# Hi/lo weight split extended to expert 1, and expert 0's down-projection split moved from ScalarE/GpSimd to GpSimd/VectorE

A Trainium2 kernel in raw Bass, reviewed for correctness before it was run.

## The reference

~~~python
import math
import jax, jax.numpy as jnp
from jax import lax
import numpy as np
D_MODEL = 1024
BATCH = 1
SEQ = 512
DEPTH = 2
CHUNK = 64
Q_BLOCK = 128
HEAD_DIM = 64
A_HEADS = 4
A_V_DIM = 2 * HEAD_DIM
B_HEADS = 8
B_KV_HEADS = 2
B_GROUP = B_HEADS // B_KV_HEADS
WINDOW = 128
W_CHUNKS = WINDOW // CHUNK
BAND = (W_CHUNKS + 1) * CHUNK
C_HEADS = 8
IDX_HEADS = 4
IDX_DIM = 32
TOPK_MAX = 256
NUM_BUCKETS = 32
MAX_DISTANCE = 1024
REL_HEADS = A_HEADS + B_HEADS + C_HEADS
N_BRANCH = 3
BRANCH_WIDTH = 512
N_GROUPS = 4
EXPERTS_PER_GROUP = 4
N_EXPERTS = N_GROUPS * EXPERTS_PER_GROUP
TOP_E = 2
EXPERT_FF = 256
EPS = 1e-6
NEG = -1e30
COL_SIZES = (A_HEADS * 2 * HEAD_DIM, A_HEADS * 2 * HEAD_DIM, A_HEADS * A_V_DIM,
             B_HEADS * HEAD_DIM, B_KV_HEADS * HEAD_DIM, B_KV_HEADS * HEAD_DIM,
             C_HEADS * HEAD_DIM, HEAD_DIM, HEAD_DIM,
             IDX_HEADS * IDX_DIM, IDX_DIM, IDX_HEADS)
IN_COLS = sum(COL_SIZES)
kernel_name = 'hybrid_chunk_causal_block'
def rms_norm(x, g):
    xf = x.astype(jnp.float32)
    y = xf * lax.rsqrt(jnp.mean(xf * xf, axis=-1, keepdims=True) + EPS)
    return (y * g.astype(jnp.float32)).astype(x.dtype)
def t5_bucket(rel):
    half = NUM_BUCKETS // 2
    max_exact = half // 2
    n = jnp.abs(rel)
    n_f = jnp.maximum(n, 1).astype(jnp.float32)
    large = max_exact + (jnp.log(n_f / max_exact) / math.log(MAX_DISTANCE / max_exact)
                         * (half - max_exact)).astype(jnp.int32)
    large = jnp.minimum(large, half - 1)
    return jnp.where(rel > 0, half, 0) + jnp.where(n < max_exact, n, large)
def band_chunks(t, n_chunks):
    tc = t.reshape(t.shape[0], n_chunks, CHUNK, *t.shape[2:])
    pad = [(0, 0), (W_CHUNKS, 0)] + [(0, 0)] * (tc.ndim - 2)
    tp = jnp.pad(tc, pad)
    return jnp.concatenate([tp[:, i:i + n_chunks] for i in range(W_CHUNKS + 1)], axis=2)
def diff_attention(q, k, v, bias_tab, q_g, k_g, lam_par, subln_g, lambda_init):
    bsz, seq = q.shape[0], q.shape[1]
    n_blocks = seq // Q_BLOCK
    q = rms_norm(q, q_g) * (HEAD_DIM ** -0.5)
    k = rms_norm(k, k_g)
    lp = lam_par.astype(jnp.float32)
    lam = jnp.exp(jnp.sum(lp[0] * lp[1])) - jnp.exp(jnp.sum(lp[2] * lp[3])) + lambda_init
    q_blocks = jnp.moveaxis(q.reshape(bsz, n_blocks, Q_BLOCK, A_HEADS, 2, HEAD_DIM), 1, 0)
    starts = jnp.arange(n_blocks, dtype=jnp.int32) * Q_BLOCK
    key_pos = jnp.arange(seq, dtype=jnp.int32)
    def one_block(args):
        qb, start = args
        q_pos = start + jnp.arange(Q_BLOCK, dtype=jnp.int32)
        bias = bias_tab[t5_bucket(key_pos[None, :] - q_pos[:, None])]
        allowed = (key_pos[None, :] // CHUNK) <= (q_pos[:, None] // CHUNK)
        s = jnp.einsum('bqhmd,bkhmd->bhmqk', qb, k).astype(jnp.float32)
        s = s + jnp.transpose(bias, (2, 0, 1)).astype(jnp.float32)[None, :, None]
        s = jnp.where(allowed, s, NEG)
        p = jax.nn.softmax(s, axis=-1)
        p = p[:, :, 0] - lam * p[:, :, 1]
        return jnp.einsum('bhqk,bkhe->bqhe', p.astype(v.dtype), v)
    out = lax.map(one_block, (q_blocks, starts))
    out = jnp.moveaxis(out, 0, 1).reshape(bsz, seq, A_HEADS, A_V_DIM)
    out = rms_norm(out, subln_g) * (1.0 - lambda_init)
    return out.reshape(bsz, seq, A_HEADS * A_V_DIM)
def sliding_sink_attention(q, k, v, bias_tab, q_g, k_g, sinks):
    bsz, seq = q.shape[0], q.shape[1]
    n_chunks = seq // CHUNK
    q = rms_norm(q, q_g) * (HEAD_DIM ** -0.5)
    k = rms_norm(k, k_g)
    q = q.reshape(bsz, n_chunks, CHUNK, B_KV_HEADS, B_GROUP, HEAD_DIM)
    k_band = band_chunks(k, n_chunks)
    v_band = band_chunks(v, n_chunks)
    k_off = jnp.arange(BAND, dtype=jnp.int32) - W_CHUNKS * CHUNK
    q_off = jnp.arange(CHUNK, dtype=jnp.int32)
    bias = bias_tab[t5_bucket(k_off[None, :] - q_off[:, None])]
    bias = jnp.transpose(bias.reshape(CHUNK, BAND, B_KV_HEADS, B_GROUP), (2, 3, 0, 1)).astype(jnp.float32)
    valid = (jnp.arange(n_chunks, dtype=jnp.int32)[:, None] * CHUNK + k_off[None, :]) >= 0
    s = jnp.einsum('bcqhgd,bckhd->bchgqk', q, k_band).astype(jnp.float32) + bias
    s = jnp.where(valid[None, :, None, None, None, :], s, NEG)
    sink = sinks.astype(jnp.float32).reshape(B_KV_HEADS, B_GROUP)[None, None, :, :, None, None]
    m = jnp.maximum(jnp.max(s, axis=-1, keepdims=True), sink)
    e = jnp.exp(s - m)
    p = e / (jnp.sum(e, axis=-1, keepdims=True) + jnp.exp(sink - m))
    out = jnp.einsum('bchgqk,bckhd->bcqhgd', p.astype(v.dtype), v_band)
    return out.reshape(bsz, seq, B_HEADS * HEAD_DIM)
def dsa_attention(q, k, v, q_idx, k_idx, w_idx, bias_tab, q_g, k_g):
    bsz, seq = q.shape[0], q.shape[1]
    n_blocks = seq // Q_BLOCK
    top_k = min(TOPK_MAX, seq // 4)
    q = rms_norm(q, q_g) * (HEAD_DIM ** -0.5)
    k = rms_norm(k, k_g)
    w_idx = w_idx.astype(jnp.float32) * (IDX_HEADS ** -0.5 * IDX_DIM ** -0.5)
    def blocks(t):
        return jnp.moveaxis(t.reshape(bsz, n_blocks, Q_BLOCK, *t.shape[2:]), 1, 0)
    starts = jnp.arange(n_blocks, dtype=jnp.int32) * Q_BLOCK
    key_chunk = jnp.arange(seq, dtype=jnp.int32) // CHUNK
    gather = jax.vmap(lambda table, idx: table[idx])
    def one_block(args):
        qb, qib, wib, start = args
        q_pos = start + jnp.arange(Q_BLOCK, dtype=jnp.int32)
        q_chunk = q_pos // CHUNK
        logits = jnp.einsum('bqhd,bkd->bqhk', qib, k_idx).astype(jnp.float32)
        score = jnp.einsum('bqhk,bqh->bqk', jax.nn.relu(logits), wib)
        score = jnp.where(key_chunk[None, None, :] <= q_chunk[None, :, None], score, NEG)
        _, sel = lax.top_k(score, top_k)
        k_sel = gather(k, sel)
        v_sel = gather(v, sel)
        bias = bias_tab[t5_bucket(sel - q_pos[None, :, None])]
        ok = (sel // CHUNK) <= q_chunk[None, :, None]
        s = jnp.einsum('bqhd,bqkd->bqhk', qb, k_sel).astype(jnp.float32)
        s = s + jnp.swapaxes(bias, -1, -2).astype(jnp.float32)
        s = jnp.where(ok[:, :, None, :], s, NEG)
        p = jax.nn.softmax(s, axis=-1)
        return jnp.einsum('bqhk,bqkd->bqhd', p.astype(v.dtype), v_sel)
    out = lax.map(one_block, (blocks(q), blocks(q_idx), blocks(w_idx), starts))
    return jnp.moveaxis(out, 0, 1).reshape(bsz, seq, C_HEADS * HEAD_DIM)
def hybrid_mixer(h, rel_bias, w_in, qk_g, lam_par, subln_g, sinks, w_branch, w_gate, b_gate, w_out, lambda_init):
    bsz, seq = h.shape[0], h.shape[1]
    proj = h @ w_in
    split_points = np.cumsum(COL_SIZES)[:-1].tolist()
    aq, ak, av, bq, bk, bv, cq, ck, cv, iq, ik, iw = jnp.split(proj, split_points, axis=-1)
    oa = diff_attention(aq.reshape(bsz, seq, A_HEADS, 2, HEAD_DIM),
                        ak.reshape(bsz, seq, A_HEADS, 2, HEAD_DIM),
                        av.reshape(bsz, seq, A_HEADS, A_V_DIM),
                        rel_bias[:, :A_HEADS], qk_g[0, 0], qk_g[0, 1], lam_par, subln_g, lambda_init)
    ob = sliding_sink_attention(bq.reshape(bsz, seq, B_HEADS, HEAD_DIM),
                                bk.reshape(bsz, seq, B_KV_HEADS, HEAD_DIM),
                                bv.reshape(bsz, seq, B_KV_HEADS, HEAD_DIM),
                                rel_bias[:, A_HEADS:A_HEADS + B_HEADS], qk_g[1, 0], qk_g[1, 1], sinks)
    oc = dsa_attention(cq.reshape(bsz, seq, C_HEADS, HEAD_DIM), ck, cv,
                       iq.reshape(bsz, seq, IDX_HEADS, IDX_DIM), ik, iw,
                       rel_bias[:, A_HEADS + B_HEADS:], qk_g[2, 0], qk_g[2, 1])
    branches = jnp.stack([oa, ob, oc], axis=2)
    y = jnp.einsum('bsnw,nwd->bsnd', branches, w_branch)
    gates = jax.nn.sigmoid(h @ w_gate + b_gate).reshape(bsz, seq, N_BRANCH, D_MODEL)
    return jnp.sum(gates * y, axis=2) @ w_out
def hier_moe(h, w_rg, b_rg, w_re, b_re, w_g, w_u, w_d):
    bsz, seq = h.shape[0], h.shape[1]
    g_logits = (h @ w_rg + b_rg).astype(jnp.float32)
    g_prob = jax.nn.softmax(g_logits, axis=-1)
    _, g_sel = lax.top_k(g_logits, 1)
    p_group = jnp.take_along_axis(g_prob, g_sel, axis=-1)
    e_logits = (h @ w_re + b_re).astype(jnp.float32).reshape(bsz, seq, N_GROUPS, EXPERTS_PER_GROUP)
    e_in_group = jnp.take_along_axis(e_logits, g_sel[..., None], axis=2)[:, :, 0]
    e_val, e_sel = lax.top_k(e_in_group, TOP_E)
    weights = jax.nn.softmax(e_val, axis=-1) * p_group
    expert_id = g_sel * EXPERTS_PER_GROUP + e_sel
    gate = jnp.sum(jax.nn.one_hot(expert_id, N_EXPERTS, dtype=jnp.float32) * weights[..., None], axis=2)
    hid = jax.nn.silu(jnp.einsum('bsd,edf->bsef', h, w_g)) * jnp.einsum('bsd,edf->bsef', h, w_u)
    hid = hid * gate[..., None].astype(hid.dtype)
    return jnp.einsum('bsef,efd->bsd', hid, w_d)
def setup_inputs(seed: int = 0) -> dict:
    key = jax.random.key(seed)
    ks = jax.random.split(key, 20)
    def nrm(k, shape, scale):
        return jax.random.normal(k, shape, jnp.float32) * scale
    return {
        'x': nrm(ks[0], (BATCH, SEQ, D_MODEL), 1.0),
        'rel_bias': nrm(ks[1], (NUM_BUCKETS, REL_HEADS), 0.5),
        'norm_mix_g': 1.0 + nrm(ks[2], (DEPTH, D_MODEL), 0.05),
        'w_in': nrm(ks[3], (DEPTH, D_MODEL, IN_COLS), D_MODEL ** -0.5),
        'qk_norm_g': 1.0 + nrm(ks[4], (DEPTH, N_BRANCH, 2, HEAD_DIM), 0.05),
        'diff_lambda': nrm(ks[5], (DEPTH, 4, HEAD_DIM), 0.1),
        'diff_subln_g': 1.0 + nrm(ks[6], (DEPTH, A_V_DIM), 0.05),
        'sinks': nrm(ks[7], (DEPTH, B_HEADS), 0.5),
        'w_branch': nrm(ks[8], (DEPTH, N_BRANCH, BRANCH_WIDTH, D_MODEL), BRANCH_WIDTH ** -0.5),
        'w_gate': nrm(ks[9], (DEPTH, D_MODEL, N_BRANCH * D_MODEL), D_MODEL ** -0.5),
        'b_gate': nrm(ks[10], (DEPTH, N_BRANCH * D_MODEL), 0.02),
        'w_out': nrm(ks[11], (DEPTH, D_MODEL, D_MODEL), D_MODEL ** -0.5),
        'norm_ffn_g': 1.0 + nrm(ks[12], (DEPTH, D_MODEL), 0.05),
        'w_router_group': nrm(ks[13], (DEPTH, D_MODEL, N_GROUPS), D_MODEL ** -0.5),
        'b_router_group': nrm(ks[14], (DEPTH, N_GROUPS), 0.01),
        'w_router_expert': nrm(ks[15], (DEPTH, D_MODEL, N_EXPERTS), D_MODEL ** -0.5),
        'b_router_expert': nrm(ks[16], (DEPTH, N_EXPERTS), 0.01),
        'w_ff_gate': nrm(ks[17], (DEPTH, N_EXPERTS, D_MODEL, EXPERT_FF), D_MODEL ** -0.5),
        'w_ff_up': nrm(ks[18], (DEPTH, N_EXPERTS, D_MODEL, EXPERT_FF), D_MODEL ** -0.5),
        'w_ff_down': nrm(ks[19], (DEPTH, N_EXPERTS, EXPERT_FF, D_MODEL), EXPERT_FF ** -0.5),
    }
def reference(x, rel_bias, norm_mix_g, w_in, qk_norm_g, diff_lambda, diff_subln_g, sinks,
              w_branch, w_gate, b_gate, w_out, norm_ffn_g, w_router_group, b_router_group,
              w_router_expert, b_router_expert, w_ff_gate, w_ff_up, w_ff_down):
    for l in range(DEPTH):
        lambda_init = 0.8 - 0.6 * math.exp(-0.3 * l)
        h = rms_norm(x, norm_mix_g[l])
        x = x + hybrid_mixer(h, rel_bias, w_in[l], qk_norm_g[l], diff_lambda[l], diff_subln_g[l],
                             sinks[l], w_branch[l], w_gate[l], b_gate[l], w_out[l], lambda_init)
        h = rms_norm(x, norm_ffn_g[l])
        x = x + hier_moe(h, w_router_group[l], b_router_group[l], w_router_expert[l], b_router_expert[l],
                         w_ff_gate[l], w_ff_up[l], w_ff_down[l])
    return x
_drawn_inputs = setup_inputs
def setup_inputs(seed=0):
    import zlib
    import numpy as np
    out = dict(_drawn_inputs(seed))
    spreads = {}
    factors = {'sinks': 8.0, 'b_gate': 2.763, 'b_router_group': 3.116, 'b_router_expert': 3.148}
    for name, (base, spread) in spreads.items():
        noise = np.random.default_rng([zlib.crc32(name.encode()), seed]).standard_normal(out[name].shape)
        drawn = base * np.exp(spread * noise) if base else spread * noise
        out[name] = __import__('jax').numpy.asarray(drawn.astype(out[name].dtype))
    for name, factor in factors.items():
        out[name] = (out[name] * factor).astype(out[name].dtype)
    return out
~~~

## The kernel before

This version passed the check below.

Parts that the change does not touch are left out, as marked.

~~~python
import itertools
import math
from contextlib import ExitStack
import numpy as np
import concourse.bass as bass
from concourse import mybir
F32 = mybir.dt.float32
F32R = mybir.dt.float32r
I32 = mybir.dt.int32
ALU = mybir.AluOpType
ACT = mybir.ActivationFunctionType
AX = mybir.AxisListType
P = 128
D_MODEL, SEQ, DEPTH = 1024, 512, 2
CHUNK, HD = 64, 64
A_HEADS, B_HEADS, B_KV, C_HEADS = 4, 8, 2, 8
IDX_HEADS, IDX_DIM = 4, 32
TOP_K = min(256, SEQ // 4)
N_BUCKETS, MAX_DIST = 32, 1024
REL_HEADS = A_HEADS + B_HEADS + C_HEADS
N_BRANCH, WIDTH = 3, 512
N_GROUPS, PER_GROUP = 4, 4
N_EXPERTS = N_GROUPS * PER_GROUP
FF = 256
EPS = 1e-6
NEG = -1e30
LOWEST = -3e38
TAKEN_BELOW = -2e38
TT = SEQ // P
KT = D_MODEL // P
RAW_SLOTS = 3
UNIT_KT = 2
SPAN = 640
CAPACITY = P
POW_AFTER = (5, 7, 10, 13)
ROUNDS_AT = {1: 8, 2: 10, 3: 2, 4: 12, 5: 10}
ROUND_SLOTS = (1, 2, 3, 5, 9, 13)
FIRST_STAIR = 6
SCALED_BETWEEN = 43
DENSE_ORDER = [("gate", 0, 0), ("gate", 0, 1), ("gate", 1, 0), ("gate", 1, 1), ("y", 0, 0), ("y", 0, 1),
               ("gate", 2, 0), ("y", 1, 0), ("y", 1, 1), ("gate", 2, 1), ("y", 2, 0), ("y", 2, 1)]
EARLY_Y2 = 8
SPLIT_SLOT = {0: 32, 1: 33, 2: 34, 4: 45, 5: 46}
MAX_OVER = 2 * SEQ // (CAPACITY + 1)
MORE = SEQ // CAPACITY - 1
SLOTS_OF_PART = ((0, 3, 6), (1, 4, 7), (2, 5, 8))
AHEAD = 3
ROW_RUN = 2
EXPERT_AT = [PER_GROUP * (e % N_GROUPS) + e // N_GROUPS for e in range(N_EXPERTS)]
PIECES = 3
FIRST_SPLIT, SPLIT_FROM = 2, 2
PIECE_ORDER = [(2, 2), (2, 0), (2, 1), (3, 0), (3, 1)]
for e in range(4, N_EXPERTS):
    PIECE_ORDER += [(e, 0), (e, 1), (e - 1, 2)]
PIECE_ORDER.append((N_EXPERTS - 1, 2))
def slot_of(e, part):
    return SLOTS_OF_PART[part][e % AHEAD]
def loaded(e, part):
    return (16 if part == 2 else 64) * (e // AHEAD + 1)
def copied(e):
    return e + 1 if SPLIT_FROM else min(e + 1, FIRST_SPLIT) + max(0, e - N_EXPERTS + 1)
def split_parts(e):
    return 2 * (e - FIRST_SPLIT + 1)
P_CHUNKS = [("I", 2816, 292), ("Aq", 0, 512), ("Ak", 512, 512), ("Bq", 1536, 512),
            ("Bkv", 2048, 256), ("Cq", 2304, 512), ("Av", 1024, 512)]
UNITS_K = KT // UNIT_KT
T_BLOCKS = {"I": 3, "Aq": 4, "Ak": 4, "Av": 0, "Bq": 4, "Bkv": 2, "Cq": 4}
ROW_MIX, ROW_FFN, ROW_BGATE, ROW_QK, ROW_SUBLN, N_ROWS = 0, 8, 16, 40, 46, 47
class Job:
    def __init__(self, g):
        self.g = g
        unit, self.i = divmod(g, TT)
        if unit < A_HEADS:
            self.name, self.u, self.pair = "A", unit, None
            self.heads = [unit]
        else:
            self.pair = unit - A_HEADS
            self.name = "B" if self.pair < B_HEADS // 2 else "C"
            self.u = self.pair % (B_HEADS // 2)
            first = A_HEADS + 2 * self.pair
            self.heads = [first, first + 1]
# ... lines 82 to 88 left out
N_JOBS = (A_HEADS + (B_HEADS + C_HEADS) // 2) * TT
JOBS = [Job(g) for g in range(N_JOBS)]
A_JOBS = A_HEADS * TT
SLOTS = N_JOBS + 3
ROWS_SCALED, ROWS_TURNED = 4, 5
def scored_together(g):
    return JOBS[g | 1].nk <= 2 * P
SCORED = list(itertools.accumulate(0 if scored_together(g) and g % 2 == 0 else 1 for g in range(N_JOBS)))
SCORED = [n + (scored_together(g) and g % 2 == 0) for g, n in enumerate(SCORED)]
# ... lines 98 to 108 left out
OUT_CHUNK = len(P_CHUNKS) + len(DENSE_ORDER)
N_CHUNKS = OUT_CHUNK + 2
P_FILLS = sum(T_BLOCKS.values())
# ... lines 112 to 139 left out
def hybrid_block(nc, x, rel_bias, norm_mix_g, w_in, qk_norm_g, diff_lambda, diff_subln_g, sinks, w_branch,
# ... lines 141 to 153 left out
    def sb(name, shape, dt=F32):
        return ctx.enter_context(nc.sbuf_tensor(name, shape, dt))
    def sem(name):
        return ctx.enter_context(nc.semaphore(name))
    with ctx:
        def low_twin(name, shape, dt):
            with nc.sbuf_tensor(name, shape, dt) as twin:
                return twin
        X_low = low_twin("X_low", [P, TT, D_MODEL], F32R)
        X = sb("X", [P, TT, D_MODEL])
# ... lines 164 to 166 left out
        raw = sb("raw", [P, RAW_SLOTS, UNIT_KT, 512])
        w_hi = sb("w_hi", [P, 2, UNIT_KT, 512], F32R)
        w_lo_raw = low_twin("w_lo_raw", [P, 2, UNIT_KT, 512], F32)
        w_lo = sb("w_lo", [P, 2, UNIT_KT, 512], F32R)
# ... lines 171 to 285 left out
        slots_low += [X_low[:, 0:2, :].rearrange("p a n -> p (a n)"), X_low[:, 2:4, :].rearrange("p a n -> p (a n)"),
                      w_lo[:, :, :, :].rearrange("p a k n -> p (a k n)")]
        def splits(e):
            return FIRST_SPLIT <= e < N_EXPERTS
        def first_native(e):
# ... lines 291 to 299 left out
        def gate_up_low(e, part):
            return tiles_of(slots_low[slot_of(e, part)])
        def down_rows(e):
            return slots_raw[slot_of(e, 2)].rearrange("p (k n) -> p k n", k=2)
        def down_low(e):
            return slots_low[slot_of(e, 2)].rearrange("p (k n) -> p k n", k=2)
        def arrived(e, part):
            return (down_in if part == 2 else gate_up_in)[e % AHEAD]
        def in_runs(src):
            return src.rearrange("a (j p k) n -> p (a j) (k n)", p=P, k=ROW_RUN)
        banks = [ctx.enter_context(nc.psum_tensor(f"bank{i}", [P, 512], F32)) for i in range(8)]
        G = banks[0:4]
        S = banks[4:6]
        T = banks[6:8]
        O = banks[7]
        turn_banks = (T[0], T[1], S[0], S[1])
        first_banks = (S[0], G[1], G[2], G[3])
        mid = nc.dram_tensor("residual_dram", (SEQ, D_MODEL), F32, kind="Internal").ap()
        rows_in = (x.rearrange("b t d -> (b t) d"), mid)
        rows_out = (mid, out.rearrange("b t d -> (b t) d"))
        toep = nc.dram_tensor("toeplitz_dram", (REL_HEADS, SPAN), F32, kind="Internal").ap()
        stair = nc.dram_tensor("staircase_dram", (REL_HEADS, P * (SPAN + 1)), F32, kind="Internal").ap()
        xn_dram = nc.dram_tensor("normed_dram", (SEQ, D_MODEL), F32, kind="Internal").ap()
# ... lines 323 to 498 left out
        def _(sp):
# ... lines 500 to 578 left out
            for l in range(DEPTH):
# ... lines 580 to 605 left out
                def load_piece(e, part):
# ... lines 607 to 613 left out
                    if part < 2:
                        for half, w in enumerate((w_ff_gate, w_ff_up)):
                            src = layer_of(w, l)[:, EXPERT_AT[e], part * 512:(part + 1) * 512, :]
                            sp.dma_start(gate_up_piece(e, part)[:, half].rearrange("p (j k) n -> p j (k n)", k=ROW_RUN),
                                         in_runs(src)).then_inc(arrived(e, part), 16)
                    else:
                        sp.dma_start(down_rows(e),
                                     layer_of(w_ff_down, l)[:, EXPERT_AT[e]].rearrange("a (k p) n -> p (a k) n", p=P)
                                     ).then_inc(arrived(e, part), 16)
                sp.wait_ge(g_free, 4 * OUT_CHUNK)
                sp.dma_start(ffn_gain, layer_of(norm_ffn_g, l).broadcast_to([P, D_MODEL])).then_inc(gain_in, 16)
# ... lines 625 to 646 left out
                def over_weights(i):
                    e = sp.value_load(over_expert[0:1, i:i + 1], min_val=0, max_val=N_EXPERTS - 1)
                    le = l * N_EXPERTS + e
                    for part in range(PIECES):
# ... lines 651 to 657 left out
                        if part < 2:
                            for half, w in enumerate((w_ff_gate, w_ff_up)):
                                src = w.rearrange("l e d f -> (l e) d f")[bass.ds(le, 1), part * 512:(part + 1) * 512, :]
                                sp.dma_start(gate_up_piece(at, part)[:, half].rearrange("p (j k) n -> p j (k n)", k=ROW_RUN),
                                             in_runs(src)).then_inc(arrived(at, part), 16)
                        else:
                            src = w_ff_down.rearrange("l e f d -> (l e) f d")[bass.ds(le, 1)]
                            sp.dma_start(down_rows(at),
                                         src.rearrange("a (k p) n -> p (a k) n", p=P)).then_inc(arrived(at, part), 16)
                over_blocks(sp, over_weights)
                if l < DEPTH - 1:
# ... lines 669 to 671 left out
                if l < DEPTH - 1:
                    for t in range(TT):
                        sp.dma_start(X[:, t, :], rows_out[l][t * P:(t + 1) * P, :]).then_inc(x_in[t], 16)
        @block.gpsimd
        def _(pool):
            nc.gpsimd.memset(o_rows[:, 1, 1, :], 1.0).then_inc(pre_half, 1)
            nc.gpsimd.memset(half_neg[:, :], -0.5).then_inc(pre_half, 1)
            def pow_step(dst, src, n):
                return nc.gpsimd.tensor_tensor(dst, src, half_neg[:, 0:n], ALU.pow)
            def split(n):
                w = P_CHUNKS[units[n][1]][2] if units[n][0] == "in" else 512
# ... lines 683 to 687 left out
                if n != UNITS_K:
                    nc.gpsimd.tensor_scalar(w_hi[:, two, :, 0:w], raw[:, slot, :, 0:w], 1.0, 0.0,
                                            ALU.mult, ALU.add).then_inc(split_hi, 1)
                    pool.wait_ge(split_hi, n + 1 if n < UNITS_K else n)
                for kk in range(UNIT_KT):
                    if n == UNITS_K:
                        pool.wait_ge(hi_by_left, kk + 1)
                    last = nc.gpsimd.tensor_tensor(w_lo[:, two, kk, 0:w], raw[:, slot, kk, 0:w],
                                                   w_hi[:, two, kk, 0:w].bitcast(F32), ALU.subtract)
                last.then_inc(split_done, 1)
            pool.wait_ge(pre_half, 2)
            for l in range(DEPTH):
# ... lines 700 to 712 left out
                def gain_step(t, c):
                    pool.wait_ge(g_free, 4 * (OUT_CHUNK + c) + t + 1)
                    cols = slice(c * 512, (c + 1) * 512)
                    in_order = lambda rows: rows.rearrange("p (a n k) -> p a k n", n=P, k=ROW_RUN)
                    nc.gpsimd.tensor_tensor(xn[:, t, cols].rearrange("p (a k n) -> p a k n", n=P, k=ROW_RUN),
                                            in_order(X[:, t, cols]), in_order(ffn_gain[:, cols]),
                                            ALU.mult).then_inc(x_gained, 1)
# ... lines 720 to 735 left out
                pow_step(row_rs[:, 1, :], row_ms[:, 1, :], TT).then_inc(rs_done, 1)
                gain_step(TT - 1, 1)
                pool.wait_ge(slots_known, 1)
                pool.wait_ge(xn_out, 16 * TT)
                def gather_tokens(e):
                    if e >= 2:
                        pool.wait_ge(et_turned, 2 * (e - 1))
                    if e < N_EXPERTS:
                        rows = slot_token[:, EXPERT_AT[e]:EXPERT_AT[e] + 1]
                    else:
                        pool.wait_ge(e_known, 1)
                        rows = over_slot[:, 0:1]
                    nc.gpsimd.indirect_dma_start(
                        out=gather_rows[:, e % 2, :], out_offset=None, in_=xn_dram,
                        in_offset=bass.IndirectOffsetOnAxis(ap=rows, axis=0),
                        bounds_check=SEQ - 1, oob_is_err=False).then_inc(gathered[l][e % 2], 16)
                def add_rows(e):
                    pool.wait_ge(y_left, e + 1)
                    pool.wait_ge(y_right, e + 1)
                    if e == 0:
                        pool.wait_ge(x_stored, 16 * TT)
                    if e >= N_GROUPS:
                        pool.wait_ge(y_out[l][e % 4], 16 * (e // 4))
                    rows = slot_token[:, EXPERT_AT[e]:EXPERT_AT[e] + 1]
                    nc.gpsimd.indirect_dma_start(
                        out=rows_out[l], out_offset=bass.IndirectOffsetOnAxis(ap=rows, axis=0),
                        in_=xn[:, e % 4, :], in_offset=None, bounds_check=SEQ - 1, oob_is_err=False,
                        compute_op=ALU.add).then_inc(y_out[l][e % 4], 16)
                def weights_lo(e):
                    rows = down_rows(e)
                    for c in range(1 if e else 2):
                        pool.wait_ge(down_hi, 2 * e + c + 1)
                        for f in range(2):
                            last = nc.gpsimd.tensor_tensor(down_low(e)[:, f, c * 512:(c + 1) * 512],
                                                           rows[:, f, c * 512:(c + 1) * 512],
                                                           w_hi[:, c, f, :].bitcast(F32), ALU.subtract)
                        last.then_inc(down_lo, 1)
                def rows_added(b):
                    return 16 * (N_EXPERTS // 4 + (b == (N_EXPERTS - 1) % 4))
                def add_last_rows():
                    e = N_EXPERTS - 1
                    half_rows = rows_out[l].rearrange("t (c n) -> (t c) n", c=2)
                    pool.wait_ge(y_out[l][e % 4], 16 * (e // 4))
                    for c, ready in enumerate((y_left, y_right)):
                        pool.wait_ge(ready, e + 1)
                        nc.gpsimd.indirect_dma_start(
                            out=half_rows, out_offset=bass.IndirectOffsetOnAxis(ap=half_token[:, c:c + 1], axis=0),
                            in_=xn[:, e % 4, c * 512:(c + 1) * 512], in_offset=None, bounds_check=2 * SEQ - 1,
                            oob_is_err=False, compute_op=ALU.add).then_inc(y_out[l][e % 4], 16)
                gather_tokens(0)
                gather_tokens(1)
                pool.wait_ge(halves_known, 2)
                weights_lo(0)
                gather_tokens(2)
                for e in range(N_EXPERTS):
                    if e + 3 <= N_EXPERTS:
                        gather_tokens(e + 3)
                    if 1 <= e < N_EXPERTS - 1:
                        weights_lo(e)
                    if l == DEPTH - 1 and e == N_EXPERTS - 1:
                        pool.drain()
                    if e >= 1:
                        add_rows(e - 1)
                add_last_rows()
                pool.wait_ge(over_known, 1)
                def over_rows(i):
                    if i:
                        if i == 1:
                            pool.wait_ge(et_turned, 2 * (N_EXPERTS + 1))
                        else:
                            pool.wait_ge(e_turned, 2 * (i - 1))
                        nc.gpsimd.indirect_dma_start(
                            out=gather_rows[:, 0, :], out_offset=None, in_=xn_dram,
                            in_offset=bass.IndirectOffsetOnAxis(ap=over_slot[:, i:i + 1], axis=0),
                            bounds_check=SEQ - 1, oob_is_err=False).then_inc(e_got[l], 16)
                    else:
                        for b in range(4):
                            pool.wait_ge(y_out[l][b], rows_added(b))
                    pool.wait_ge(e_rows, 2 * (i + 1))
                    nc.gpsimd.indirect_dma_start(
                        out=rows_out[l], out_offset=bass.IndirectOffsetOnAxis(ap=over_slot[:, i:i + 1], axis=0),
                        in_=xn[:, 0, :], in_offset=None, bounds_check=SEQ - 1, oob_is_err=False,
                        compute_op=ALU.add).then_inc(e_out[l], 16)
# ... lines 819 to 824 left out
        def _(pe):
# ... lines 826 to 879 left out
            def out_tail(first_unit):
                def unit_tile(u, t):
                    n = first_unit + u
                    pe.wait_ge(split_done, n + 1)
                    for kk in range(UNIT_KT):
                        kt = u * UNIT_KT + kk
                        last = three(G[t][:, :], hT_hi[:, kt, t * P:(t + 1) * P], hT_lo[:, kt, t * P:(t + 1) * P],
                                     w_hi[:, n % 2, kk, :], w_lo[:, n % 2, kk, :], kt == 0, kt == KT - 1)
                    return last
                for t in range(TT - 1):
# ... lines 890 to 899 left out
                rows_turned(1, 3)
                router_parts(1, 0, TT - 1).then_inc(logits_done, 1)
                router_parts(0, TT - 1, TT)
                router_parts(1, TT - 1, TT).then_inc(logits_done, 1)
            def rows_chunk(k, first_unit, width, lhs_hi, lhs_lo, between=None, n_units=UNITS_K):
                out_banks = banks[4:8] if k == OUT_CHUNK else G
# ... lines 906 to 1076 left out
            def gate_up(e):
# ... lines 1078 to 1083 left out
                for kt in range(KT):
                    part, kk = divmod(kt, 4)
                    if kk == 0:
                        pe.wait_ge(arrived(e, part), loaded(e, part))
                    rows = slice(kt * P, (kt + 1) * P)
                    if kt < first_native(e):
# ... lines 1090 to 1116 left out
            def down(e):
                pe.wait_ge(hidT_done, e + 1)
                if e == N_EXPERTS - 1:
                    pe.wait_ge(arrived(e, 2), loaded(e, 2))
                for c in range(2):
                    if e < N_EXPERTS - 1 and (c == 0 or e == 0):
                        pe.wait_ge(down_lo, e + 2 if e else c + 1)
                    elif e < N_EXPERTS - 1:
                        pe.wait_ge(down_lo_dve, e)
# ... lines 1126 to 1138 left out
            for l in range(DEPTH):
# ... lines 1140 to 1238 left out
                def over_block(i):
# ... lines 1240 to 1252 left out
                    for part in range(2):
                        pe.wait_ge(arrived(at, part), loaded(at, part))
                        for kk in range(4):
                            kt = 4 * part + kk
# ... lines 1257 to 1265 left out
                    pe.wait_ge(e_hidT, i + 1)
                    pe.wait_ge(arrived(at, 2), loaded(at, 2))
                    w = down_rows(at)
                    for c in range(2):
# ... lines 1270 to 1279 left out
        def _(act):
# ... lines 1281 to 1435 left out
            def et_out(e):
# ... lines 1437 to 1449 left out
                if native:
                    nc.scalar.activation(et[:, e % 2, 0:native], S[0][:, 0:native], ACT.Copy).then_inc(et_act, 1)
                if splits(e):
                    if native < 512:
                        nc.scalar.activation(et_hi[:, e % 2, native:512], S[0][:, native:512],
                                             ACT.Copy).then_inc(et_hi_done, 1)
                    act.wait_ge(et_turned, 2 * e + 2)
                    nc.scalar.activation(et_hi[:, e % 2, 512:1024], S[1][:, :], ACT.Copy).then_inc(et_hi_done, 1)
            def gate_up_hi(e, part):
                first = 0 if part else SPLIT_FROM
                act.wait_ge(arrived(e, part), loaded(e, part))
                nc.scalar.activation(high_of(e, part), gate_up_piece(e, part)[:, :, first:4, :], ACT.Copy).then_inc(gu_hi, 1)
            def weights_hi(e):
                act.wait_ge(arrived(e, 2), loaded(e, 2))
                for c in range(2):
                    if e:
                        act.wait_ge(down_done, 2 * (e - 1) + c + 1)
                    nc.scalar.activation(w_hi[:, c, :, :], down_rows(e)[:, :, c * 512:(c + 1) * 512],
                                         ACT.Copy).then_inc(down_hi, 1)
            def rows_down(e):
                act.wait_ge(down_done, 2 * e + 1)
# ... lines 1471 to 1486 left out
            for l in range(DEPTH):
# ... lines 1488 to 1514 left out
                for kk in range(UNIT_KT):
                    nc.scalar.activation(w_hi[:, n % 2, kk, :], raw[:, n % RAW_SLOTS, kk, :],
                                         ACT.Copy).then_inc(hi_by_left, 1)
                for c in range(len(P_CHUNKS)):
# ... lines 1519 to 1521 left out
                        index_relu(n)
                    chunk_out(c)
                    for n in range(4, 6 if c == 1 else 4):
                        index_relu(n)
                    if T_BLOCKS[P_CHUNKS[c][0]]:
                        chunk_roots(c)
                    for n in range(6, 12 if c == 1 else 6):
                        index_relu(n)
                attention()
                act.wait_ge(g_free, 4 * OUT_CHUNK)
                act.dma_start(slot_id, slot_ids).then_inc(slots_in, 16)
                act.dma_start(X[:, :, :], rows_in[l].rearrange("(t p) d -> p t d", p=P)).then_inc(x_back, 16)
                for t in range(TT):
                    sum_squares(t, 0)
                for t in range(TT):
                    turned_hi(0, t)
                sum_squares(0, 1)
                turned_hi(1, 0)
                sum_squares(1, 1)
                turned_hi(1, 1)
                sum_squares(2, 1)
                turned_hi(1, 2)
                turned_hi(1, 3)
                act.wait_ge(rs_done, TT + 1)
                for t in range(TT):
                    act.wait_ge(x_gained, TT + t + 1 if t < TT - 1 else 2 * TT)
                    nc.scalar.activation(xn[:, t, :], xn[:, t, :], ACT.Copy,
                                         scale=row_rs[:, 1, t:t + 1]).then_inc(xn_done, 1)
                    act.wait_ge(xn_done, 2 * TT + t + 1)
                    act.dma_start(xn_dram[t * P:(t + 1) * P, :], xn[:, t, :]).then_inc(xn_out, 16)
                weights_hi(0)
                et_out(0)
                act.wait_ge(rexp_in, 1)
                nc.scalar.activation(rt[:, 0:2, :], rt[:, 0:2, :], ACT.Exp).then_inc(rexp_out, 1)
                for e in range(N_EXPERTS + 1):
                    if e < N_EXPERTS:
                        act.wait_ge(gu_done, e + 1)
                        if e >= 2:
                            act.wait_ge(hid_done, e - 1)
                        nc.scalar.activation(sq[:, e % 2, 0:FF], G[e % 2][:, 0:FF], ACT.Silu).then_inc(silu_done, 1)
                    if e < N_EXPERTS - 1:
                        et_out(e + 1)
                    if splits(e + 2):
                        gate_up_hi(e + 2, 0)
                    if 1 <= e < N_EXPERTS - 1:
                        weights_hi(e)
                    if e >= 1:
                        rows_down(e - 1)
                    if e < N_EXPERTS - 1:
                        hidden_hi(e)
                    if e == N_EXPERTS - 1:
                        et_out(e + 1)
                    if splits(e + 2):
                        gate_up_hi(e + 2, 1)
                act.wait_ge(over_known, 1)
                def over_act(i):
                    if i:
                        act.wait_ge(e_turned, 2 * i - 1)
                        nc.scalar.activation(et[:, 0, 0:512], S[0][:, :], ACT.Copy).then_inc(e_et, 1)
                    act.wait_ge(e_gu, i + 1)
                    nc.scalar.activation(sq[:, 0, 0:FF], G[0][:, 0:FF], ACT.Silu).then_inc(e_silu, 1)
# ... lines 1583 to 1591 left out
        def _(v):
# ... lines 1593 to 1603 left out
            def norm_lo(t):
                for a in range(2):
# ... lines 1606 to 1608 left out
                    nc.vector.tensor_tensor(hT_lo[:, part, rows],
                                            banks[4 + 2 * (t % 2) + a][:, :].rearrange("p (q n) -> p q n", q=4),
                                            hT_hi[:, part, rows].bitcast(F32), ALU.subtract).then_inc(nlo_done, 1)
            def out_rows(t, c):
                v.wait_ge(g_done, 4 * (OUT_CHUNK + c) + t + 1)
# ... lines 1614 to 1616 left out
            def turned_lo(a, t):
# ... lines 1618 to 1620 left out
                nc.vector.tensor_tensor(dst[:, 0:4, cols], banks[4 + t][:, :].rearrange("p (q n) -> p q n", q=4),
                                        hi[:, 0:4, cols].bitcast(F32), ALU.subtract).then_inc(nlo_done, 1)
            def mix_out():
                v.wait_ge(x_back, 16)
# ... lines 1625 to 1785 left out
            def rows_lo(b):
                v.wait_ge(ohi_done, 2 * b + 1)
                nc.vector.scalar_tensor_tensor(oT_lo[:, b, :], T[0][:, :], sub_gain[:, 0:1],
                                               oT_hi[:, b, :].bitcast(F32), ALU.mult, ALU.subtract).then_inc(ohi_done, 1)
                v.wait_ge(ohi_done, 2 * b + 2)
                v.sem_inc(t_free, 1)
            def pair_lo(q, src):
                v.wait_ge(ohi_done, 2 * (A_HEADS + q) + 1)
                nc.vector.tensor_tensor(oT_lo[:, q % 4, :], src, oT_hi[:, q % 4, :].bitcast(F32),
                                        ALU.subtract).then_inc(ohi_done, 1)
            def branch_out(n, c, t):
                dt = 4 * c + t
# ... lines 1798 to 1809 left out
            def mixed_lo(dt):
                v.wait_ge(y2_hi, dt + 1)
                nc.vector.scalar_tensor_tensor(hT_lo[:, dt, :], G[dt % 4][:, :], 0.5, hT_hi[:, dt, :].bitcast(F32),
                                               ALU.mult, ALU.subtract).then_inc(g_free, 1)
            def attention():
                for s in range(SLOTS):
# ... lines 1816 to 1846 left out
            def route():
                for n, rows in enumerate((slice(0, 3 * P), slice(3 * P, 4 * P))):
                    v.wait_ge(logits_done, n + 1)
                    nc.vector.tensor_copy(ytmp[0:40, rows], G[n][0:40, rows]).then_inc(parts_copied, 1)
                v.wait_ge(logits_summed, 1)
# ... lines 1852 to 1908 left out
            def route_rest():
# ... lines 1910 to 1914 left out
                for n, values in ((14, best), (15, second)):
                    link(nc.vector.tensor_tensor(four(9), is_best[:, :, 0, :], values[:, :, 1:5], ALU.mult))
                    link(nc.vector.tensor_reduce(one(n), four(9), AX.X, ALU.add))
                nc.vector.tensor_tensor(rt[:, 1, 0:TT], one(15), one(14), ALU.subtract).then_inc(rexp_in, 1)
                link(nc.vector.tensor_tensor(prod, pick, eids[:, :].unsqueeze(1).unsqueeze(1).broadcast_to(
                    [P, 2, TT, N_EXPERTS]), ALU.mult))
# ... lines 1921 to 1923 left out
            def route_over():
# ... lines 1925 to 1934 left out
                from_zero, past, more, expert = (over_calc[:, n, :] for n in range(4))
                link(nc.vector.tensor_scalar(from_zero, top8[:, :], 1.0, None, ALU.subtract))
                link(nc.vector.tensor_scalar(past, from_zero, 2.0 * N_EXPERTS - 0.5, None, ALU.is_gt))
                link(nc.vector.scalar_tensor_tensor(more, from_zero, N_EXPERTS - 0.5, past, ALU.is_gt, ALU.add))
# ... lines 1939 to 1953 left out
            def route_rows():
# ... lines 1955 to 1959 left out
                link(nc.vector.scalar_tensor_tensor(later, block, float(N_EXPERTS), eid[:, :, :], ALU.mult, ALU.add))
                link(nc.vector.tensor_scalar(later, later, N_EXPERTS - 1.5, None, ALU.subtract))
                for k in range(2):
                    last = nc.vector.tensor_tensor(a_cmp[:, k], top8[:, :].unsqueeze(1).broadcast_to([P, TT, 8]),
# ... lines 1964 to 1990 left out
            def et_out(e):
                v.wait_ge(et_turned, 2 * e + 2)
                if e >= 2:
                    v.wait_ge(gu_done, e - 1)
                if not splits(e):
                    nc.vector.tensor_copy(et[:, e % 2, 512:1024], S[1][:, :]).then_inc(et_dve, 1)
                    return
                his = 2 if SPLIT_FROM < 4 else 1
                before = his * (e - FIRST_SPLIT)
                if SPLIT_FROM < 4:
                    cols = slice(P * SPLIT_FROM, 512)
                    v.wait_ge(et_hi_done, before + 1)
                    nc.vector.tensor_tensor(et_lo[:, e % 2, cols], S[0][:, cols], et_hi[:, e % 2, cols].bitcast(F32),
                                            ALU.subtract)
                v.wait_ge(et_hi_done, before + his)
                nc.vector.tensor_tensor(et_lo[:, e % 2, 512:1024], S[1][:, :], et_hi[:, e % 2, 512:1024].bitcast(F32),
                                        ALU.subtract).then_inc(et_dve, 1)
            def gate_up_lo(e, part):
                first = 0 if part else SPLIT_FROM
                v.wait_ge(gu_hi, split_parts(e - 1) + part + 1)
                nc.vector.tensor_tensor(gate_up_low(e, part)[:, :, first:4, :], gate_up_piece(e, part)[:, :, first:4, :],
                                        high_of(e, part).bitcast(F32), ALU.subtract).then_inc(gu_lo, 1)
            def down_lo_half(e):
                v.wait_ge(down_hi, 2 * e + 2)
                nc.vector.tensor_tensor(down_low(e)[:, :, 512:1024], down_rows(e)[:, :, 512:1024],
                                        w_hi[:, 1, :, :].bitcast(F32), ALU.subtract).then_inc(down_lo_dve, 1)
            def hidden_lo(e):
                v.wait_ge(hid_turned, e + 1)
                v.wait_ge(hidT_hi, e + 1)
                nc.vector.tensor_tensor(hid_lo[:, e % 2, :], T[e % 2][:, 0:FF], hid_hi[:, e % 2, :].bitcast(F32),
                                        ALU.subtract).then_inc(hidT_done, 1)
            def rows_right(e):
                v.wait_ge(down_done, 2 * (e + 1))
                if e >= 4:
                    v.wait_ge(y_out[l][e % 4], 16 * (e // 4))
                if e == 0:
                    v.wait_ge(w_known, 1)
                nc.vector.tensor_scalar(xn[:, e % 4, 512:1024], G[3][:, :], slot_weight[:, EXPERT_AT[e]:EXPERT_AT[e] + 1],
                                        None, ALU.mult).then_inc(y_right, 1)
            def experts():
                et_out(0)
                route_rest()
                for e in range(N_EXPERTS + 1):
                    if e == 1:
                        v.wait_ge(w_counted, 1)
                        nc.vector.tensor_copy(slot_weight[:, :], T[1][:, 0:N_EXPERTS]).then_inc(w_known, 1)
                    if e < N_EXPERTS:
                        v.wait_ge(silu_done, e + 1)
                        if e >= 2:
                            v.wait_ge(hid_turned, e - 1)
                        nc.vector.tensor_tensor(sq[:, e % 2, FF:2 * FF], sq[:, e % 2, 0:FF], G[e % 2][:, FF:2 * FF],
                                                ALU.mult).then_inc(hid_done, 1)
                    if e < N_EXPERTS - 1:
                        et_out(e + 1)
                    if splits(e + 1):
                        gate_up_lo(e + 1, 1)
                    if e == 0:
                        hidden_lo(e)
                        route_over()
                    if splits(e + 2):
                        gate_up_lo(e + 2, 0)
                    if 1 <= e < N_EXPERTS - 1:
                        down_lo_half(e)
                    if e == N_EXPERTS - 1:
                        v.wait_ge(hid_turned, e + 1)
                        nc.vector.tensor_copy(pT[:, e % 2, 0:FF], T[e % 2][:, 0:FF]).then_inc(hidT_done, 1)
                        et_out(e + 1)
                    elif 1 <= e < N_EXPERTS:
                        hidden_lo(e)
                    if e >= 1:
                        rows_right(e - 1)
                    if e == 1:
                        route_rows()
                    if e in (3, 5):
                        route_blocks((3, 5).index(e))
                    if e == 7:
                        v.wait_ge(e_counted, 1)
                        nc.vector.tensor_copy(over_weight[:, :], T[1][:, 392:400])
                        nc.vector.tensor_scalar(over_slot[:, :], T[1][:, 384:392], float(SEQ), None,
                                                ALU.add).then_inc(e_known, 1)
            nc.vector.memset(bias[0:CHUNK, :, SEQ - CHUNK:SEQ], -NEG).then_inc(pre_set, 1)
            v.wait_ge(pre_set, 1)
            def constants():
                v.wait_ge(pre_c, 16 * 5)
                for m in range(MORE):
                    last = nc.vector.tensor_scalar(block_ids[:, m * N_EXPERTS:(m + 1) * N_EXPERTS], eids[:, :],
                                                   m * N_EXPERTS + 1.0, None, ALU.add)
                for i in range(8):
                    last = nc.vector.memset(listed_ids[:, i:i + 1], float(i))
                last.then_inc(pre_eids, 1)
# ... lines 2081 to 2084 left out
            for l in range(DEPTH):
# ... lines 2086 to 2106 left out
                nc.vector.tensor_tensor(wr_lo[:, :, :], wr[:, :, :], wr_hi[:, :, :].bitcast(F32),
                                        ALU.subtract).then_inc(wr_split, 1)
                for m in range(2):
                    last = nc.vector.tensor_tensor_reduce(sq[:, m, 0:HD], lam_rows[:, 2 * m * HD:(2 * m + 1) * HD],
# ... lines 2111 to 2118 left out
                v.wait_ge(lam_exped, 1)
                link(nc.vector.tensor_tensor(lam_dif[:, :], lam_exp[:, 1:2], lam_exp[:, 0:1], ALU.subtract))
                nc.vector.tensor_tensor(neg_lam[:, :], lam_dif[:, :], lconst[:, 0:1],
                                        ALU.subtract).then_inc(gains_ready, 1)
                v.wait_ge(gains_ready, 1)
                at = 0
# ... lines 2125 to 2176 left out
_INS = ["x", "rel_bias", "norm_mix_g", "w_in", "qk_norm_g", "diff_lambda", "diff_subln_g", "sinks", "w_branch",
        "w_gate", "b_gate", "w_out", "norm_ffn_g", "w_router_group", "b_router_group", "w_router_expert",
        "b_router_expert", "w_ff_gate", "w_ff_up", "w_ff_down"]
def kernel(**inputs):
# ... lines 2181 to 2184 left out
    constants = {
# ... lines 2186 to 2188 left out
        "expert_ids": np.tile(np.arange(N_EXPERTS, dtype=np.float32), (P, 1)),
        "token_ids": np.ascontiguousarray(np.arange(-SEQ, 0, dtype=np.float32).reshape(TT, P).T),
        "slot_ids": np.tile(slot_ranks(), (P, 1)),
# ... lines 2192 to 2194 left out
    for name in _INS + list(constants):
        a = np.ascontiguousarray(inputs[name] if name in inputs else constants[name])
        arrays[f"in_{name}"] = a
        args.append(nc.dram_tensor(f"in_{name}", a.shape, mybir.dt.from_np(a.dtype), kind="ExternalInput").ap())
    args.append(nc.dram_tensor("out_rows", (1, SEQ, D_MODEL), F32, kind="ExternalOutput").ap())
# ... lines 2200 to 2203 left out
~~~

## The change

The change lowers `FIRST_SPLIT` to 1, so expert 1's gate and up weights also run as float32r high and low parts from k-tile 2 on, instead of natively in fp32. ScalarE makes expert 1's high parts as soon as the router matmuls are done, and VectorE subtracts the low parts around `et_out(0)`. To free ScalarE for this, GpSimd now rounds expert 0's down weights into `w_hi`. VectorE forms their low part in trip 0, after `route_over()`.

~~~diff
--- before.py
+++ after.py
@@ -47,9 +47,9 @@
 AHEAD = 3
 ROW_RUN = 2
 EXPERT_AT = [PER_GROUP * (e % N_GROUPS) + e // N_GROUPS for e in range(N_EXPERTS)]
 PIECES = 3
-FIRST_SPLIT, SPLIT_FROM = 2, 2
+FIRST_SPLIT, SPLIT_FROM = 1, 2
 PIECE_ORDER = [(2, 2), (2, 0), (2, 1), (3, 0), (3, 1)]
 for e in range(4, N_EXPERTS):
     PIECE_ORDER += [(e, 0), (e, 1), (e - 1, 2)]
 PIECE_ORDER.append((N_EXPERTS - 1, 2))
@@ -762,15 +762,18 @@
                         in_=xn[:, e % 4, :], in_offset=None, bounds_check=SEQ - 1, oob_is_err=False,
                         compute_op=ALU.add).then_inc(y_out[l][e % 4], 16)
                 def weights_lo(e):
                     rows = down_rows(e)
-                    for c in range(1 if e else 2):
-                        pool.wait_ge(down_hi, 2 * e + c + 1)
-                        for f in range(2):
-                            last = nc.gpsimd.tensor_tensor(down_low(e)[:, f, c * 512:(c + 1) * 512],
-                                                           rows[:, f, c * 512:(c + 1) * 512],
-                                                           w_hi[:, c, f, :].bitcast(F32), ALU.subtract)
-                        last.then_inc(down_lo, 1)
+                    pool.wait_ge(down_hi, 2 * e + 1)
+                    for f in range(2):
+                        last = nc.gpsimd.tensor_tensor(down_low(e)[:, f, 0:512], rows[:, f, 0:512],
+                                                       w_hi[:, 0, f, :].bitcast(F32), ALU.subtract)
+                    last.then_inc(down_lo, 1)
+                def first_weights_hi():
+                    pool.wait_ge(arrived(0, 2), loaded(0, 2))
+                    for c in range(2):
+                        nc.gpsimd.tensor_scalar(w_hi[:, c, :, :], down_rows(0)[:, :, c * 512:(c + 1) * 512], 1.0, 0.0,
+                                                ALU.mult, ALU.add).then_inc(down_hi, 1)
                 def rows_added(b):
                     return 16 * (N_EXPERTS // 4 + (b == (N_EXPERTS - 1) % 4))
                 def add_last_rows():
                     e = N_EXPERTS - 1
@@ -784,9 +787,9 @@
                             oob_is_err=False, compute_op=ALU.add).then_inc(y_out[l][e % 4], 16)
                 gather_tokens(0)
                 gather_tokens(1)
                 pool.wait_ge(halves_known, 2)
-                weights_lo(0)
+                first_weights_hi()
                 gather_tokens(2)
                 for e in range(N_EXPERTS):
                     if e + 3 <= N_EXPERTS:
                         gather_tokens(e + 3)
@@ -1548,9 +1551,11 @@
                     nc.scalar.activation(xn[:, t, :], xn[:, t, :], ACT.Copy,
                                          scale=row_rs[:, 1, t:t + 1]).then_inc(xn_done, 1)
                     act.wait_ge(xn_done, 2 * TT + t + 1)
                     act.dma_start(xn_dram[t * P:(t + 1) * P, :], xn[:, t, :]).then_inc(xn_out, 16)
-                weights_hi(0)
+                act.wait_ge(logits_done, 2)
+                gate_up_hi(1, 0)
+                gate_up_hi(1, 1)
                 et_out(0)
                 act.wait_ge(rexp_in, 1)
                 nc.scalar.activation(rt[:, 0:2, :], rt[:, 0:2, :], ACT.Exp).then_inc(rexp_out, 1)
                 for e in range(N_EXPERTS + 1):
@@ -2027,9 +2032,11 @@
                     v.wait_ge(w_known, 1)
                 nc.vector.tensor_scalar(xn[:, e % 4, 512:1024], G[3][:, :], slot_weight[:, EXPERT_AT[e]:EXPERT_AT[e] + 1],
                                         None, ALU.mult).then_inc(y_right, 1)
             def experts():
+                gate_up_lo(1, 0)
                 et_out(0)
+                gate_up_lo(1, 1)
                 route_rest()
                 for e in range(N_EXPERTS + 1):
                     if e == 1:
                         v.wait_ge(w_counted, 1)
@@ -2041,13 +2048,18 @@
                         nc.vector.tensor_tensor(sq[:, e % 2, FF:2 * FF], sq[:, e % 2, 0:FF], G[e % 2][:, FF:2 * FF],
                                                 ALU.mult).then_inc(hid_done, 1)
                     if e < N_EXPERTS - 1:
                         et_out(e + 1)
-                    if splits(e + 1):
+                    if splits(e + 1) and e:
                         gate_up_lo(e + 1, 1)
                     if e == 0:
                         hidden_lo(e)
                         route_over()
+                        for c in range(2):
+                            v.wait_ge(down_hi, c + 1)
+                            nc.vector.tensor_tensor(down_low(0)[:, :, c * 512:(c + 1) * 512],
+                                                    down_rows(0)[:, :, c * 512:(c + 1) * 512],
+                                                    w_hi[:, c, :, :].bitcast(F32), ALU.subtract).then_inc(down_lo, 1)
                     if splits(e + 2):
                         gate_up_lo(e + 2, 0)
                     if 1 <= e < N_EXPERTS - 1:
                         down_lo_half(e)
~~~

## The check

The check is the build for the chip, then a run in the instruction-level simulator with its race detector on. The run must end, and the outputs must be finite and agree with the reference within bounds. The ways it can end:

A. it passes
B. a data race: two accesses to the same memory (SBUF, PSUM or DRAM) that nothing orders, a PSUM bank conflict among them
C. a semaphore race: a wait that different increments can meet, or an increment or clear that is not ordered with a wait and can change what the wait sees
D. deadlock or hang: instructions wait on each other for ever, whether the build finds the cycle, the simulator stops, or the run times out
E. NaN or inf turns up in an output or on the way
F. wrong values: finite, but they differ from the reference by more than the check allows
G. a read of memory that was never written or still holds another tile's data, or an access out of bounds
H. the build refuses the kernel: no space, an operand or instruction that the hardware rules do not allow, or a check of the builder such as low-precision accumulation
I. the chip stops the program with an error

## The review, before the run

**`down_lo` (least trusted).** GpSimd used to make every increment; now two engines share them. VectorE makes #1 and #2 in trip 0 (`down_low(0)`, c = 0 and 1). GpSimd makes #3 in `weights_lo(1)`. PE waits with `pe.wait_ge(down_lo, e + 2 if e else c + 1)`, so for 1 and 2 in `down(0)` and for 3 in `down(1)`.

For the wait on 2 to mean "VectorE wrote both halves", #3 must be ordered after #2. The visible chain into #3 is:
- `weights_lo(1)` waits `down_hi >= 3`.
- That count comes from ScalarE's `weights_hi(1)`, c = 0, which waits `down_done >= 1`.
- `down_done` 1 is `down(0)` c = 0, which needed only `down_lo >= 1`.

The chain starts at VectorE #1, not #2. GpSimd's other waits before #3 include `et_turned >= 6` in `gather_tokens(4)`. On the visible code that needs VectorE only up to `et_out(1)`, which precedes #1.

So #1 plus GpSimd's #3 could satisfy PE's wait for 2 while VectorE's second subtract is unfinished. In time VectorE should win easily, but no visible wait says so. The order would be closed if PE transposed hidden rows of expert 1 before `down(0)`, because `hid_done` 2 follows #2 on VectorE. That PE loop is hidden. ScalarE runs `weights_hi(e)` and `rows_down(e - 1)` before `hidden_hi(e)`, which suggests `down(e - 1)` comes first. For e >= 1 the kernel gives VectorE its own `down_lo_dve`; expert 0 does not use it.

**`down_hi`.** This count is mixed too: GpSimd makes #1 and #2, ScalarE #3 onward. VectorE's `v.wait_ge(down_hi, c + 1)` for c = 1 needs GpSimd #2, while ScalarE #3 again follows only the c = 0 chain. One indirect order exists: `gather_tokens(2)` is issued after `first_weights_hi()`, and ScalarE's `et_out(2)` needs that gather. It rests on GpSimd issue order implying completion. Elsewhere the kernel waits on `split_hi` even between its own GpSimd instructions.

**`w_hi` data.** Before GpSimd overwrites it, `gain_step(TT - 1, 1)` has waited for the last `g_free`, so the output matmuls are finished. ScalarE's rewrite of half c waits `down_done >= c + 1`. Safe if the counts mean what they should.

**`gu_hi` / `gu_lo`.** `split_parts(0)` = 0, so expert 1 waits for 1 and 2 and expert 2 for 3 and 4. ScalarE issues (1,0), (1,1), (2,0), (2,1). VectorE issues the same order, and `splits(e + 1) and e` prevents a duplicate (1,1). Counts match.

**`et_hi_done`.** `before` = 0 for expert 1 and 2 for expert 2; ScalarE gives two per split expert. `et_dve` still gets one per expert.

**Reused memory.** `high_of(1, .)` and `slots_low[3]`, `slots_low[4]` are written much earlier than before. `act.wait_ge(logits_done, 2)` covers router operands, and VectorE inherits it through `gu_hi`. The aliases are hidden, so some risk of a data race remains. Expert 4's low parts come after `gu_done` 3, so reuse is safe.

**Deadlock.** ScalarE's new wait needs only PE router work, and ScalarE has already produced its share of the inputs, the high parts. `gate_up_lo` waits on ScalarE instructions placed before `rexp_in`. GpSimd makes expert 0's highs without needing `down_lo`. No cycle seen.

**Shapes and numerics.** Both new operand slices are `[P, 2, 512]`. The GpSimd rounding uses the same `tensor_scalar` form as `split`. Three-product splitting for expert 1 matches what later experts already do.

Chances: A 0.29, B 0.12, C 0.46, D 0.04, E 0.01, F 0.03, G 0.02, H 0.02, I 0.01.

Forecast: C

## The result

The version failed with a semaphore race.

~~~text
SemaphoreRace: Activation (I-12292) increments semaphore 217:down_hi from 2 to 3 and is not ordered after DVE (I-15443)'s wait for it >= 2, which can be met by Pool (I-1968) (incremented it to 2) and also by this update: on hardware the wait may pass after either.
~~~

## The repair

A later version passed the same check. Against the failing version:

~~~diff
--- before.py
+++ after.py
@@ -1458,18 +1458,20 @@
                                              ACT.Copy).then_inc(et_hi_done, 1)
                     act.wait_ge(et_turned, 2 * e + 2)
                     nc.scalar.activation(et_hi[:, e % 2, 512:1024], S[1][:, :], ACT.Copy).then_inc(et_hi_done, 1)
             def gate_up_hi(e, part):
                 first = 0 if part else SPLIT_FROM
                 act.wait_ge(arrived(e, part), loaded(e, part))
                 nc.scalar.activation(high_of(e, part), gate_up_piece(e, part)[:, :, first:4, :], ACT.Copy).then_inc(gu_hi, 1)
             def weights_hi(e):
                 act.wait_ge(arrived(e, 2), loaded(e, 2))
+                if e == 1:
+                    act.wait_ge(down_lo, 2)
                 for c in range(2):
                     if e:
                         act.wait_ge(down_done, 2 * (e - 1) + c + 1)
                     nc.scalar.activation(w_hi[:, c, :, :], down_rows(e)[:, :, c * 512:(c + 1) * 512],
                                          ACT.Copy).then_inc(down_hi, 1)
             def rows_down(e):
                 act.wait_ge(down_done, 2 * e + 1)
                 if e == 0:
                     act.wait_ge(w_known, 1)
~~~

## Why

The fault is that `down_hi` gained a second incrementing engine, while a wait on it still assumes that the count says who arrived.

Before the change, ScalarE made every `down_hi` increment, in `weights_hi(e)`. With one in-order engine, count 2 could only mean that both halves of expert 0 were rounded. After the change the first increments are these:
- Count 1 and count 2: GpSimd, in `first_weights_hi()`, for c = 0 and c = 1.
- Count 3: ScalarE, in `weights_hi(1)` with c = 0.

VectorE consumes the first two in trip 0 with `v.wait_ge(down_hi, c + 1)`. Its wait for 2 is the c = 1 pass. `down_lo_half(e)` waits `2 * e + 2`, which is at least 4, so no other VectorE wait shown asks for 2. That matches the message: Pool brought the count to 2, Activation brought it from 2 to 3, and the DVE wait is for >= 2.

What holds ScalarE's third increment back is `act.wait_ge(down_done, 2 * (e - 1) + c + 1)`, which is `down_done >= 1`. PE reaches that after the first half of `down(0)`, and of `down_lo` that half needs only count 1. Its other visible wait, `hidT_done >= 1`, is met by `hidden_lo(0)`, which VectorE runs before its `down_hi` waits. VectorE posts `down_lo` 1 on its c = 0 subtract, before the wait for 2. So the chain into ScalarE's increment starts one step too early. It proves that VectorE took GpSimd's first increment, but says nothing about its wait for the second.

By those waits, GpSimd's first increment plus ScalarE's could also make 2. VectorE would then subtract `w_hi[:, 1]` before GpSimd had finished writing it. In the simulated run GpSimd's increment came first; the tool reports the missing order, not a wrong value.

The repair adds two lines to `weights_hi`: `if e == 1:` and `act.wait_ge(down_lo, 2)`. VectorE posts `down_lo` 2 on its second subtract, after its wait for `down_hi >= 2`. ScalarE therefore cannot make count 3 until that wait has passed and the read of `w_hi[:, 1]` is complete. The wait must stand before the c = 0 activation, because that one makes count 3; at c = 1 it would come too late. This adds a real order, so it cures the fault and does not merely silence the check. It is the whole repair.

The same line also orders `down_lo`. GpSimd's `down_lo` 3 in `weights_lo(1)` needs `down_hi >= 3`, which now follows `down_lo` 2, so PE's wait for 2 cannot be met without VectorE's second subtract.

The rest of the change played no part: `FIRST_SPLIT` = 1, the early `gate_up_hi(1, .)` and `gate_up_lo(1, .)`, and `act.wait_ge(logits_done, 2)` all stay in the version that passed.

Two things are not settled. The tool reported one race, so it is unknown whether it would also have rejected `down_lo`. The PE order that the review named as closing `down_lo` works through `hid_done` 2, which also follows VectorE's wait for `down_hi >= 2`; it would have ordered ScalarE's increment too, and the message says that this increment was not ordered. On the visible waits `down_lo` therefore had the same gap. It is also unknown whether the checker discounts the path through `gather_tokens(2)` because GpSimd issue order is not completion, or because it requires order after the wait itself.

## On a chip

Possible but improbable harm, not run: if GpSimd's second rounding outlasted everything up to ScalarE's `down_hi` increment, VectorE could form half of expert 0's low weights from a stale or partly written `w_hi` half, giving wrong values with no error. The code's waits allow it; the Trainium skill's "GPSIMD Engine Reference" says consecutive Pool instructions are no barrier between its cores, but whether the later issue of `gather_tokens(2)` proves the rounding complete on a chip is not settled here. In time the margin looks wide, since a matmul half and ScalarE's own work come before that increment.

## The review in hindsight

The forecast was right. The deciding step was to list who makes each increment of the two counts that had changed hands and to follow the third one backwards: "`down_done` 1 is `down(0)` c = 0, which needed only `down_lo >= 1`." Carried over to `down_hi`, it became "ScalarE #3 again follows only the c = 0 chain", which is the missing order in the tool's message.

The message named the count that the review ranked second. The review named `down_lo` as the place least to be trusted and put `down_hi` after it, with the indirect path through `gather_tokens(2)` as a possible order. It did note the weakness itself: that path "rests on GpSimd issue order implying completion." The path also leads only from GpSimd's second increment to ScalarE's. It never passes through VectorE's wait, and the message complains that the increment is "not ordered after DVE (I-15443)'s wait". Asking for that order as well would have put the two counts level: both third increments hang on the same PE loop that is left out, because `hid_done` 2 follows VectorE's wait for `down_hi >= 2` as well as its second subtract.

## What to carry to other kernels

When work moves to another engine but keeps its semaphore, list the increments with the engine that makes each, and look at every wait on that semaphore that a different mix of increments could meet. Check that the first increment of the engine that continues the count (here ScalarE) is ordered after each wait it could satisfy early; a chain that begins at the previous chunk's completion is one step short. Two repairs to consider, each to be checked against the remaining waits and data accesses, are to hold that increment behind a completion signal of the waiter's last chunk, as this repair does, or to give each engine a count of its own, as this kernel does for e >= 1 with `down_lo_dve`.
